# A change to a kernel

A Trainium2 kernel in Tile for eight cores. Each change is traced through the code before it is run; then its result is given, and at the end why.

## The inputs

From the reference program:

~~~python
D_MODEL = 1024
BATCH = 1
SEQ = 1024
DEPTH = 1
CHUNK = 64
MEM_TOKENS = 256
SSM_WIDTH = D_MODEL // 2
SSM_GROUP_CH = 16
SSM_GROUPS = SSM_WIDTH // SSM_GROUP_CH
SSM_STATE = 64
FOX_WIDTH = D_MODEL - SSM_WIDTH
FOX_HEAD_DIM = 64
FOX_HEADS = FOX_WIDTH // FOX_HEAD_DIM
Q_BLOCK = 128
IN_PROJ_COLS = SSM_WIDTH + 3 * FOX_WIDTH + FOX_HEADS
XA_HEADS = 4
XA_HEAD_DIM = D_MODEL // XA_HEADS
FFN_HIDDEN = int(math.ceil(8 * D_MODEL / 3 / 256) * 256)
RMS_EPS = 1e-6
NEG_INF = -1e30
DT_MIN = 1e-3
DT_MAX = 1e-1
kernel_name = "hybrid_s5_fox_memxattn_block"
~~~

The reference program's inputs, by name, type and shape, before any split over the cores:

~~~text
x: bfloat16 [1, 1024, 1024]
mem: bfloat16 [1, 256, 1024]
mix_pre_g: bfloat16 [1024]
w_in: bfloat16 [1024, 2056]
ssm_a_re: bfloat16 [32, 64]
ssm_a_im: bfloat16 [32, 64]
ssm_log_dt: bfloat16 [32]
ssm_b_re: bfloat16 [32, 64, 16]
ssm_b_im: bfloat16 [32, 64, 16]
ssm_c_re: bfloat16 [32, 16, 64]
ssm_c_im: bfloat16 [32, 16, 64]
ssm_d: bfloat16 [512]
ssm_glu_w: bfloat16 [512, 512]
ssm_glu_b: bfloat16 [512]
fox_f_bias: bfloat16 [8]
ssm_out_g: bfloat16 [512]
fox_out_g: bfloat16 [512]
w_out: bfloat16 [1024, 1024]
mix_post_g: bfloat16 [1024]
xa_pre_g: bfloat16 [1024]
mem_g: bfloat16 [1024]
xa_wq: bfloat16 [1024, 1024]
xa_wkv: bfloat16 [1024, 2048]
xa_wo: bfloat16 [1024, 1024]
xa_post_g: bfloat16 [1024]
ffn_pre_g: bfloat16 [1024]
w_gate: bfloat16 [1024, 2816]
w_up: bfloat16 [1024, 2816]
w_down: bfloat16 [2816, 1024]
ffn_post_g: bfloat16 [1024]
~~~

## The kernel

This version passes the check below. Parts that the changes do not touch are left out, as marked.

~~~python
import math
from contextlib import ExitStack
import concourse.bass as bass
import concourse.tile as tile
from concourse.libnrt import (PhysicalAddress, get_dma_mask_from_physical,
                              logical_to_physical_core_id)
from concourse import mybir
BF = mybir.dt.bfloat16
FH = mybir.dt.float16
F32 = mybir.dt.float32
ALU = mybir.AluOpType
ACT = mybir.ActivationFunctionType
AX = mybir.AxisListType
P = 128
TWO_PI = 6.2831845
MAGIC = 12582912.0
EPS = 1e-6
NCORES = 8
HID = 2816
def input_shard_spec():
    eight = ("core_a", "core_b", "hbm")
    four = ("core_a", "core_b")
    return {
        "mem": (None, "hbm", None),
# ... lines 25 to 36 left out
def bc(ap, axis, n):
    u = ap.unsqueeze(axis)
    shape = list(u.shape)
    shape[axis] = n
    return u.broadcast_to(shape)
# ... lines 42 to 45 left out
def _body(tc, ins, outs):
    nc = tc.nc
    V, S, G, T, Y = nc.vector, nc.scalar, nc.gpsimd, nc.tensor, nc.sync
# ... lines 49 to 51 left out
    with ctx:
        per = ctx.enter_context(tc.sbuf_pool(name="per", bufs=1))
        ps = ctx.enter_context(tc.psum_pool(name="ps", bufs=1))
        def bank(shape, dt=F32, name="bk"):
            return ps.tile(shape, dt, name=name, tag="s", bufs=3)
        def mbank(shape, dt=F32, name="mb"):
            return ps.tile(shape, dt, name=name, tag="m", bufs=1)
        def wide(shape, dt=F32, name="wd"):
            return ps.tile(shape, dt, name=name, tag="w", bufs=2)
        pidS = S.partition_id()
        pidY = Y.partition_id()
        ident = per.tile([P, P], BF, name="ident")
        idh = per.tile([P, P], FH, name="idh")
        idf = per.tile([P, P], F32, name="idf")
        wo_all = per.tile([P, 8, 1024], BF, name="wo_all", tag="wout")
        wos = wo_all[:, 0:4]
        wof = wo_all[:, 4:8]
        glw = per.tile([64, 8, 512], BF, name="glw", tag="glw")
        mnM = per.tile([P, 8, 1024], FH, name="mnM", tag="mnM")
        mnN = per.tile([P, 8, 1024], FH, name="mnN", tag="mnN")
        gt = per.tile([64, 8, P], FH, name="gt")
        fx = per.tile([P, 8, 64], FH, name="fx")
        xown = per.tile([P, 1024], BF, name="xown")
        g_mpost = per.tile([P, 1024], BF, name="g_mpost")
        g_xpost = per.tile([P, 1024], BF, name="g_xpost")
        g_fpost = per.tile([P, 1024], BF, name="g_fpost")
        gains = per.tile([P, 32], F32, name="gains")
        gmem, gxa, gffn = gains[:, 0:8], gains[:, 8:16], gains[:, 16:24]
        gso, gfo = gains[:, 24:28], gains[:, 28:32]
        glb = per.tile([1, 512], BF, name="glb")
        ones = per.tile([P, P], BF, name="ones")
        mhalf = per.tile([P, 8], F32, name="mhalf")
        coll = ctx.enter_context(ExitStack())
        early_stack = ExitStack()
        ea = early_stack.enter_context(tc.sbuf_pool(name="early", bufs=1))
        xp = early_stack.enter_context(tc.sbuf_pool(name="xp", bufs=1))
        wr = ea.tile([P, 8, 4, 64], BF, name="wr", tag="rot")
# ... lines 89 to 98 left out
        for i in range(4):
            xq.append(xp.tile([P, 2, 1024], BF, name=f"x{i}", offset=i * 4096))
# ... lines 101 to 105 left out
        def rstd_of(dst, ssq, n, eps):
            w = ssq.shape[1]
            tmp = per.tile([P, w], F32, name="ms", tag="ms", bufs=4)
            G.tensor_scalar(out=tmp[:], in0=ssq, scalar1=1.0 / n, scalar2=eps,
                            op0=ALU.mult, op1=ALU.add)
            G.tensor_tensor(out=dst, in0=tmp[:], in1=mhalf[:, 0:w], op=ALU.pow)
        def rstd_of2(dst, sa, sb, eps):
            tmp = per.tile([P, 1], F32, name="ms1", tag="ms", bufs=4)
            G.tensor_scalar(out=tmp[:], in0=sa, scalar1=sb, scalar2=eps,
                            op0=ALU.add, op1=ALU.add)
            G.tensor_tensor(out=dst, in0=tmp[:], in1=mhalf[:, 0:1], op=ALU.pow)
        def early(shape, dt, name, **kw):
            return ea.tile(shape, dt, name=name, **kw)
        def t2k(name):
            return ea.tile([P, 512], F32, name=name, tag="t2k", bufs=4)
        def frac_neg(dst, src, tmp):
            V.tensor_scalar(out=tmp, in0=src, scalar1=MAGIC, scalar2=None, op0=ALU.add)
# ... lines 123 to 134 left out
        G.memset(ident[:], 0.0)
        G.affine_select(out=ident[:], in_=ident[:], compare_op=ALU.not_equal, fill=1.0,
                        base=0, pattern=[[-1, P]], channel_multiplier=1)
        G.dma_start(out=row[:], in_=ins["ssm_log_dt"][:].unsqueeze(0))
        G.dma_start(out=par[:, 0:4], in_=ins["ssm_a_re"].rearrange("g n -> n g"))
        G.dma_start(out=par[:, 4:8], in_=ins["ssm_a_im"].rearrange("g n -> n g"))
        G.dma_start(out=par[:, 8:72].rearrange("p (g j) -> p g j", g=4),
                    in_=ins["ssm_b_re"].rearrange("g n j -> n g j"))
        G.dma_start(out=par[:, 72:136].rearrange("p (g j) -> p g j", g=4),
                    in_=ins["ssm_b_im"].rearrange("g n j -> n g j"))
# ... lines 145 to 147 left out
        G.dma_start(out=c_b[:, 0], in_=ins["ssm_c_re"].rearrange("g i n -> (g i) n"))
        G.dma_start(out=c_b[:, 1], in_=ins["ssm_c_im"].rearrange("g i n -> (g i) n"))
        ssx = early([P, 8], F32, "ssx")
        rsx = early([P, 8], F32, "rsx")
        xT = xp.tile([P, 8, 1024], BF, name="xT", offset=16384)
        rB = early([P, 2, 512], F32, "rB")
        qa = early([69, 1024], FH, "qa")
        ka = early([69, 1024], FH, "ka")
        uT = early([P, 1024], FH, "uT")
        vN = early([P, 8, 65], FH, "vN")
# ... lines 158 to 166 left out
        kc = early([P, 8, 5], FH, "kc")
        qc = early([P, 8, 5], FH, "qc")
# ... lines 169 to 179 left out
        V.tensor_scalar(out=dph2[:], in0=dph[:], scalar1=0.25, scalar2=None, op0=ALU.add)
        V.tensor_scalar(out=scl[:], in0=sgn[:], scalar1=-TWO_PI, scalar2=None, op0=ALU.mult)
        V.tensor_scalar(out=scl2[:], in0=sgn[:], scalar1=TWO_PI, scalar2=None, op0=ALU.mult)
        V.tensor_copy(out=idh[:], in_=ident[:])
        V.tensor_copy(out=idf[:], in_=ident[:])
        V.tensor_copy(out=idd[:], in_=bc(ident[0:64, 0:64], 1, 2))
# ... lines 186 to 189 left out
        gp = early([P, 4, 16, 16], BF, "gp")
        cm2 = early([P, 4, 8, 16], BF, "cm2")
        ex = early([P, 4, 15, 16], BF, "ex")
# ... lines 193 to 204 left out
        G.memset(gp[:, :, 0:7], 0.0)
        G.memset(ex[:], 0.0)
        V.memset(pin[:], 0.0)
        for k in range(8):
            V.tensor_copy(out=adiag[:, 7 - k], in_=ident[:, k * 16:(k + 1) * 16])
        for g in range(4):
            V.tensor_copy(out=pin[64:128, g, 7], in_=ident[64:128, 64 + g * 16:80 + g * 16])
        cc = coll.enter_context(tc.collective(
            replica_groups=groups, shared_outs=[mnM[:], mnN[:], gt[:], fx[:]], sems=4))
        sem_m, sem_n, sem_gt, sem_fx = cc.sems
        wAh = early([P, 8, P], FH, "wAh")
        wBh = early([P, 8, 64], FH, "wBh")
        wVh = early([P, 8, 65], FH, "wVh")
        gmix = early([P, 8], F32, "gmix")
        def square_x(tt):
            sq = per.tile([P, 1024], BF, name="sq", tag="sqj", bufs=2)
            S.activation(out=sq[:], in_=xt[tt], func=ACT.Square, accum_out=ssx[:, tt:tt + 1])
        def xpose(tt):
            tp = bank([P, 8, P], BF, "tp")
            for k in range(8):
                T.transpose(out=tp[:, k], in_=xt[tt][:, k * 128:(k + 1) * 128], identity=ident[:])
# ... lines 226 to 228 left out
        pab = [wide([P, 2, 512], F32, "pab") for _ in range(2)]
# ... lines 230 to 237 left out
        def passV(g):
            pv = bank([P, 4, 65], F32, "pv")
# ... lines 240 to 245 left out
        def stats_x(g):
            gs = slice(4 * g, 4 * g + 4)
            rstd_of(rsx[:, gs], ssx[:, gs], 1024, EPS)
        def rows_x(g):
            rbp = bank([P, 512], F32, "rbp")
            for j in range(4):
                T.matmul(out=rbp[:, j * 128:(j + 1) * 128], lhsT=bc(rsx[:, 4 * g + j], 1, P),
                         rhs=idf[:], start=True, stop=True)
            S.copy(out=rB[:, g], in_=rbp[:])
# ... lines 255 to 263 left out
        def evac_f(g, pv):
            gs = slice(4 * g, 4 * g + 4)
            V.tensor_tensor(out=fN[:, gs], in0=pv[:, :, 64], in1=rsx[:, gs], op=ALU.mult)
        def evac_v(g, pv):
            gs = slice(4 * g, 4 * g + 4)
            V.tensor_tensor(out=vN[:, gs, 0:64], in0=pv[:, :, 0:64], in1=bc(rsx[:, gs], 2, 64),
# ... lines 270 to 273 left out
        def warm(n):
            wp = mbank([P, 512], F32, "wp")
            for _ in range(n):
                T.matmul(out=wp[:], lhsT=ones[:], rhs=bc(ones[:], 1, 4), start=True, stop=True)
        def evac_vs(g, pv):
            for j in range(4):
                S.activation(out=vN[:, 4 * g + j, 0:64], in_=pv[:, j, 0:64], func=ACT.Copy,
                             scale=rsx[:, 4 * g + j:4 * g + j + 1])
# ... lines 282 to 300 left out
        rot = early([P, 2, 512], F32, "rott")
# ... lines 302 to 306 left out
        warm(6)
        pp = mbank([P, 140], F32, "pp")
# ... lines 309 to 323 left out
        mem = early([P, 1024], BF, "mem")
        wk = early([P, 8, 256], BF, "wk")
        wv = early([P, 8, 256], BF, "wv")
        wq = early([P, 8, 256], BF, "wq")
        wo = early([P, 2, 1024], BF, "wo")
        Y.dma_start(out=mem[:], in_=ins["mem"][0])
        Y.dma_start(out=wq[:], in_=ins["xa_wq"].rearrange("(k p) c -> p k c", p=P))
        wkv = ins["xa_wkv"].rearrange("(k p) c -> p k c", p=P)
        Y.dma_start(out=wk[:], in_=wkv[:, :, bass.ds((pidY // 2) * 256, 256)])
        Y.dma_start(out=wv[:], in_=wkv[:, :, bass.ds((pidY // 2) * 256 + 1024, 256)])
        Y.dma_start(out=wo[:], in_=ins["xa_wo"].rearrange("(k p) c -> p k c", p=P))
        Y.dma_start(out=glb[:], in_=ins["ssm_glu_b"][:].unsqueeze(0))
        Y.dma_start(out=glw[:], in_=ins["ssm_glu_w"].rearrange("(r p) c -> p r c", p=64))
# ... lines 337 to 344 left out
        wg0 = per.tile([P, 8, 512], BF, name="wg0")
        wu0 = per.tile([P, 8, 512], BF, name="wu0")
# ... lines 347 to 355 left out
        T.matmul(out=pp[:, 0:136], lhsT=idd[:].rearrange("p h n -> p (h n)"), rhs=par[:],
                 start=True, stop=True)
        T.matmul(out=pp[:, 136:140], lhsT=ones[0:1], rhs=row[:], start=True, stop=True)
        V.tensor_copy(out=prm[:, 0:140], in_=pp[:, 0:140])
        square_x(2)
        square_x(3)
        S.activation(out=dtt[:], in_=ldt, func=ACT.Exp)
# ... lines 363 to 365 left out
        V.tensor_mul(out=lam[:], in0=are, in1=dtt[:])
        V.scalar_tensor_tensor(out=th[:], in0=aim, scalar=1.0 / (2 * math.pi), in1=dtt[:],
                               op0=ALU.mult, op1=ALU.mult)
        V.tensor_tensor(out=rk3, in0=bc(lam[:], 2, 9), in1=bc(kk[:], 1, 4), op=ALU.mult)
        V.tensor_scalar(out=tmp4[:], in0=th[:], scalar1=MAGIC, scalar2=None, op0=ALU.add)
        tp5 = xpose(5)
        xevac(5, tp5)
        S.activation(out=rk[:], in_=rk[:], func=ACT.Exp)
        stats_x(0)
        G.tensor_tensor(out=den[:], in0=are, in1=are, op=ALU.mult)
        G.tensor_tensor(out=w4[:], in0=aim, in1=aim, op=ALU.mult)
        G.tensor_tensor(out=den[:], in0=den[:], in1=w4[:], op=ALU.add)
        G.memset(onf[:], 1.0)
        G.memset(tri[:], 1.0)
        G.affine_select(out=tri[:], in_=tri[:], compare_op=ALU.is_ge, fill=0.0, base=0,
                        pattern=[[1, P]], channel_multiplier=-1)
        gps = mbank([P, 8], BF, "gps")
        T.transpose(out=gps[:], in_=gmn[:], identity=ident[0:8, 0:8])
        V.tensor_copy(out=gmix[:], in_=gps[:])
        V.scalar_tensor_tensor(out=thn[:], in0=tmp4[:], scalar=MAGIC, in1=th[:],
                               op0=ALU.subtract, op1=ALU.subtract)
        tp6 = xpose(6)
        xevac(6, tp6)
        V.tensor_scalar(out=ph8[:], in0=thn[:], scalar1=-8.0, scalar2=None, op0=ALU.mult)
        V.tensor_scalar(out=th[:], in0=thn[:], scalar1=-1.0, scalar2=None, op0=ALU.mult)
        tp7 = xpose(7)
        V.scalar_tensor_tensor(out=wAh[:, :, 0:64], in0=wr[:, :, 1], scalar=0.125,
                               in1=bc(gmix[:], 2, 64), op0=ALU.mult, op1=ALU.mult)
        G.tensor_tensor(out=wAh[:, :, 64:128], in0=wr[:, :, 0], in1=bc(gmix[:], 2, 64), op=ALU.mult)
        V.tensor_scalar(out=tmp4[:], in0=ph8[:], scalar1=MAGIC, scalar2=None, op0=ALU.add)
        V.tensor_tensor(out=a0, in0=bc(th[:], 2, 9), in1=bc(kk[:], 1, 4), op=ALU.mult)
        xevac(7, tp7)
        V.scalar_tensor_tensor(out=phr[:], in0=tmp4[:], scalar=MAGIC, in1=ph8[:],
                               op0=ALU.subtract, op1=ALU.subtract)
        V.tensor_scalar(out=a1, in0=a0, scalar1=dph[:, 0:1], scalar2=None, op0=ALU.add)
        V.tensor_scalar(out=a0, in0=a0, scalar1=dph2[:, 0:1], scalar2=None, op0=ALU.add)
        V.tensor_scalar(out=arg[:, 2 * NA:2 * NA + 4], in0=th[:], scalar1=0.25, scalar2=None,
                        op0=ALU.add)
        V.tensor_copy(out=arg[:, 2 * NA + 4:2 * NA + 8], in_=th[:])
        frac_neg(sc[:], arg[:], argt[:])
        square_x(5)
        G.tensor_tensor(out=rot[:, 1].rearrange("p (g c) -> p g c", g=4), in0=bc(phr[:], 2, P),
                        in1=bc(ch[:], 1, 4), op=ALU.mult)
        G.tensor_tensor(out=wVh[:, :, 0:64], in0=wr[:, :, 3], in1=bc(gmix[:], 2, 64), op=ALU.mult)
        G.tensor_tensor(out=wVh[:, :, 64:65], in0=wf[:], in1=bc(gmix[:], 2, 1), op=ALU.mult)
        rows_x(0)
        passA(0)
        S.activation(out=sc[:], in_=sc[:], func=ACT.Sin, scale=-TWO_PI)
        rtm = t2k("rtm")
        rfr = t2k("rfr")
        rab = t2k("rab")
        V.tensor_scalar(out=rtm[:], in0=rot[:, 1], scalar1=MAGIC, scalar2=None, op0=ALU.add)
        V.scalar_tensor_tensor(out=rfr[:], in0=rtm[:], scalar=MAGIC, in1=rot[:, 1],
# ... lines 419 to 422 left out
        S.activation(out=rab[:], in_=rfr[:], func=ACT.Abs)
        S.activation(out=rot[:, 1], in_=rfr[:], func=ACT.Sin, scale=scl2[:, 0:1])
        S.activation(out=rot[:, 0], in_=rab[:], func=ACT.Sin, scale=-TWO_PI, bias=hpi[:, 0:1])
        G.tensor_copy(out=cdup[:], in_=bc(c_b[:], 2, 2))
        G.memset(mq[:], 0.0)
        G.affine_select(out=mq[:], in_=mq[:], compare_op=ALU.is_ge, fill=-1e30, base=0,
                        pattern=[[-1, P]], channel_multiplier=1)
        G.memset(mk[:], 0.0)
        G.affine_select(out=mk[:], in_=mk[:], compare_op=ALU.is_ge, fill=-1e30, base=0,
                        pattern=[[1, P]], channel_multiplier=-1)
        stats_x(1)
        us_ps = bank([P, 4, P], F32, "us_ps")
        u8 = uT[64:128].rearrange("p (c s) -> p s c", s=8)
        def us_sel(hf):
            cs = slice(64 * hf, 64 * hf + 64)
# ... lines 438 to 449 left out
        V.reciprocal(out=den[:], in_=den[:])
        V.tensor_mul(out=abr[:], in0=rk3[:, :, 1], in1=sc[:, 2 * NA:2 * NA + 4])
        V.tensor_mul(out=abi[:], in0=rk3[:, :, 1], in1=sc[:, 2 * NA + 4:2 * NA + 8])
        V.tensor_scalar(out=den[:], in0=den[:], scalar1=sgn[:, 0:1], scalar2=None, op0=ALU.mult)
        V.tensor_scalar(out=abr[:], in0=abr[:], scalar1=-1.0, scalar2=None, op0=ALU.add)
        V.tensor_mul(out=u4[:], in0=abi[:], in1=aim)
        V.tensor_mul(out=fim[:], in0=abi[:], in1=are)
        V.tensor_mul(out=fre[:], in0=abr[:], in1=are)
        V.tensor_mul(out=v4[:], in0=abr[:], in1=aim)
        V.tensor_mul(out=t2[:], in0=rk3, in1=sc[:, NA:2 * NA].rearrange("p (g k) -> p g k", g=4))
        V.tensor_add(out=fre[:], in0=fre[:], in1=u4[:])
        V.tensor_sub(out=fim[:], in0=fim[:], in1=v4[:])
        V.tensor_mul(out=t1[:], in0=rk3, in1=sc[:, 0:NA].rearrange("p (g k) -> p g k", g=4))
        V.tensor_mul(out=fre[:], in0=fre[:], in1=den[:])
        V.tensor_mul(out=fim[:], in0=fim[:], in1=den[:])
# ... lines 465 to 468 left out
        V.tensor_tensor(out=bbi[:], in0=bc(fre[:], 2, 16), in1=bim, op=ALU.mult)
        V.tensor_tensor(out=w64[:], in0=bc(fim[:], 2, 16), in1=bre, op=ALU.mult)
        V.tensor_tensor(out=bbr[:], in0=bc(fre[:], 2, 16), in1=bre, op=ALU.mult)
        V.tensor_tensor(out=u64[:], in0=bc(fim[:], 2, 16), in1=bim, op=ALU.mult)
        V.tensor_add(out=bbi[:], in0=bbi[:], in1=w64[:])
        V.tensor_sub(out=bbr[:], in0=bbr[:], in1=u64[:])
# ... lines 475 to 477 left out
        cps = mbank([P, 160], BF, "cps")
        for ri in range(2):
            T.transpose(out=cps[:, ri * 64:ri * 64 + 64], in_=cdup[:, ri].rearrange("p h n -> p (h n)"),
                        identity=ident[0:64, 0:64])
        T.transpose(out=cps[:, 128:160], in_=gn[:], identity=ident[0:32, 0:32])
        rows_x(1)
        S.copy(out=cT[:].rearrange("p r n -> p (r n)"), in_=cps[:, 0:128])
        S.copy(out=gains[:], in_=cps[:, 128:160])
        us_sel(0)
        hh = t2k("hh")
        hu = t2k("hu")
        hh4 = hh[:].rearrange("p (g k j) -> p g k j", g=4, k=8)
        hu4 = hu[:].rearrange("p (g k j) -> p g k j", g=4, k=8)
        hb = early([P, 4, P], BF, "hb")
        G.tensor_tensor(out=hu4, in0=bc(bbi[:], 2, 8), in1=bc(t2[:, :, 0:8], 3, 16), op=ALU.mult)
        V.tensor_tensor(out=hh4, in0=bc(bbr[:], 2, 8), in1=bc(t1[:, :, 0:8], 3, 16), op=ALU.mult)
        V.tensor_sub(out=hb[:].rearrange("p g c -> p (g c)"), in0=hh[:], in1=hu[:])
        cre = bc(cT[:, 0].rearrange("p (g i) -> p g i", g=4), 2, 9)
        cim = bc(cT[:, 1].rearrange("p (g i) -> p g i", g=4), 2, 9)
# ... lines 497 to 501 left out
        G.tensor_tensor(out=gb[:], in0=cim, in1=bc(t2[:], 3, 16), op=ALU.mult)
        G.tensor_tensor(out=wBh[:], in0=wr[:, :, 2], in1=bc(gmix[:], 2, 64), op=ALU.mult)
        G.tensor_copy(out=dec[:], in_=bc(rk3[:, :, 8], 2, P))
        G.memset(dec[:, :, 0:1], 0.0)
        V.tensor_copy(out=ex[:, :, 7], in_=hb[:, :, 0:16])
# ... lines 507 to 509 left out
        V.tensor_tensor(out=ga[:], in0=cre, in1=bc(t1[:], 3, 16), op=ALU.mult)
        hps = mbank([P, 4, P], BF, "hps")
        for g in range(4):
            T.transpose(out=hps[:, g], in_=hb[:, g], identity=ident[:])
        bm = early([P, 4, 192], BF, "bm")
        V.tensor_copy(out=bm[:, :, 0:128], in_=hps[:])
        S.copy(out=bm[:, :, 128:192], in_=hps[:, :, 0:64])
        us_sel(1)
        us = early([P, 4, P], FH, "us")
        S.copy(out=us[:], in_=us_ps[:])
        pd = mbank([P, 65], F32, "pd")
        T.matmul(out=pd[:], lhsT=ones[0:1], rhs=row2[:], start=True, stop=True)
        V.tensor_copy(out=prm[:, 140:205], in_=pd[:])
        nfb = early([P, 1], F32, "nfb")
        V.tensor_scalar(out=nfb[:], in0=fb, scalar1=-1.0, scalar2=None, op0=ALU.mult)
        dg = early([P, 4, P], BF, "dg")
        G.tensor_tensor(out=dg[:].rearrange("p g (t i) -> p g t i", t=8), in0=bc(adiag[:], 1, 4),
                        in1=bc(d_b.rearrange("p (g i) -> p g i", g=4), 2, 8), op=ALU.mult)
        V.tensor_sub(out=gp[:, :, 7:16], in0=ga[:], in1=gb[:])
        evac_q(0)
        G.tensor_tensor(out=gc[:, :, 1:9], in0=cre[:, :, 1:9], in1=bc(t2[:, :, 1:9], 3, 16), op=ALU.mult)
        G.tensor_tensor(out=gd[:, :, 1:9], in0=cim[:, :, 1:9], in1=bc(t1[:, :, 1:9], 3, 16), op=ALU.mult)
        G.tensor_tensor(out=gc[:, :, 1:9], in0=gc[:, :, 1:9], in1=gd[:, :, 1:9], op=ALU.add)
        G.tensor_scalar(out=cm2[:], in0=gc[:, :, 1:9], scalar1=scl[:, 0:1],
                        scalar2=1.0 / TWO_PI, op0=ALU.mult, op1=ALU.mult)
        G.memset(pot[:], 0.0)
        G.tensor_copy(out=pot[:, :, 3], in_=ident[:].rearrange("p (t i) -> p t i", t=8))
        w0 = bank([P, 512], F32, "w0")
        w1 = bank([P, 512], F32, "w1")
        for g in range(4):
            T.matmul(out=w0[:, g * 128:(g + 1) * 128], lhsT=bm[:, g, 0:128], rhs=us[:, g],
                     start=True, stop=True)
        for g in range(4):
            T.matmul(out=w1[:, g * 128:(g + 1) * 128], lhsT=bm[:, g, 64:192], rhs=us[:, g],
                     start=True, stop=True)
        pv1 = passV(1)
        ssm_ = early([P, 1], F32, "ssm_")
        rsm = early([P, 1], F32, "rsm")
        sq = per.tile([P, 1024], BF, name="sq", tag="sqj", bufs=2)
        S.activation(out=sq[:], in_=mem[:], func=ACT.Square, accum_out=ssm_[:])
        rstd_of(rsm[:], ssm_[:], 1024, EPS)
        preload(ACT.Softplus)
        z0 = t2k("z0")
        z1 = t2k("z1")
        zz = t2k("zz")
        nc0 = early([P, 8], F32, "nc0")
        lf = early([P, 8], F32, "lf")
        li = early([P, 8], F32, "li")
        V.tensor_tensor(out=z0[:], in0=w0[:], in1=rot[:, 0], op=ALU.mult)
        V.tensor_tensor(out=z1[:], in0=w1[:], in1=rot[:, 1], op=ALU.mult)
        evac_f(1, pv1)
# ... lines 561 to 573 stand in the diff
        V.tensor_sub(out=li[:], in0=li[:], in1=lf[:])
        cps2 = bank([P, 8], F32, "cps2")
        T.matmul(out=cps2[:], lhsT=tri[:], rhs=lf[:], start=True, stop=False)
        T.matmul(out=cps2[:], lhsT=onf[:], rhs=li[:], start=False, stop=True)
        evac_q(1)
        passB(0)
        V.tensor_scalar(out=nc0[:], in0=cps2[:], scalar1=1.0 / 32, scalar2=None, op0=ALU.mult)
        V.tensor_copy(out=kc[:, :, 2], in_=nc0[:])
        V.tensor_sub(out=nc0[:], in0=nc0[:], in1=kc[:, :, 2])
# ... lines 583 to 597 stand in the diff
        zs = early([P, 4, P], BF, "zs")
        evac_k(0)
        V.tensor_tensor(out=zc[:].rearrange("p g c -> p (g c)"), in0=zz[:], in1=rot[:, 0], op=ALU.mult)
        mx = early([P, 8], F32, "mx")
        fsend = xp.tile([P, 8, 64], FH, name="fsend", offset=30720)
        rs8 = early([P, 8], F32, "rs8")
        pts = {}
        sm0 = []
        sms = {}
        def smax(qt):
            n = (qt + 1) * 128
            if qt >= 4:
                sm = wide([P, 1024], F32, "sm")
            elif qt == 1:
                sm = sm0[0][:, 128:512]
            else:
                sm = bank([P, 512], F32, "sm")
                sm0.append(sm)
            for c0 in range(0, n, 512):
                cn = min(512, n - c0)
                last = c0 + cn == n
                T.matmul(out=sm[:, c0:c0 + cn], lhsT=qa[:, qt * 128:(qt + 1) * 128],
                         rhs=ka[:, c0:c0 + cn], start=True, stop=not last)
                if last:
                    T.matmul(out=sm[:, n - 128:n], lhsT=ident[:], rhs=mq[:], start=False,
                             stop=True)
            sms[qt] = sm
        def rmax(qt):
            V.reduce_max(out=mx[:, qt:qt + 1], in_=sms[qt][:, 0:(qt + 1) * 128], axis=AX.X)
        def qrows_v(hf):
            hs = slice(4 * hf, 4 * hf + 4)
            V.tensor_scalar(out=qc[:, hs, 0], in0=mx[:, hs], scalar1=-1.0 / 32, scalar2=None, op0=ALU.mult)
            V.scalar_tensor_tensor(out=qc[:, hs, 1], in0=mx[:, hs], scalar=-1.0 / 32, in1=qc[:, hs, 0],
                                   op0=ALU.mult, op1=ALU.subtract)
        def qrows(hf):
            qp = bank([P, 512], F32, "qp")
            for j in range(4):
                T.matmul(out=qp[64:69, j * 128:(j + 1) * 128], lhsT=qc[:, 4 * hf + j],
                         rhs=idh[:], start=True, stop=True)
            S.copy(out=qa[64:69, hf * 512:hf * 512 + 512], in_=qp[64:69])
        def scores(hf, kt):
            q0 = max(kt * 128, hf * 512)
            n = hf * 512 + 512 - q0
            diag = kt * 128 >= hf * 512
            st = bank([P, 512], F32, "st")
            T.matmul(out=st[:, 0:n], lhsT=ka[:, kt * 128:(kt + 1) * 128],
                     rhs=qa[:, q0:q0 + n], start=True, stop=not diag)
            if diag:
                T.matmul(out=st[:, 0:128], lhsT=ident[:], rhs=mk[:], start=False, stop=True)
            pt = xp.tile([P, 512], FH, name=f"pt{hf}_{kt}", offset=16384 + 1024 * (4 * hf + kt))
            S.activation(out=pt[:, 512 - n:512], in_=st[:, 0:n], func=ACT.Exp)
            pts[hf, kt] = pt
        def values(hf):
            hs = slice(4 * hf, 4 * hf + 4)
            ov = bank([P, 4, 65], F32, "ov")
            for j in range(4):
                qt = 4 * hf + j
                for kt in range(qt + 1):
                    T.matmul(out=ov[:, j], lhsT=pts[hf, kt][:, j * 128:(j + 1) * 128],
                             rhs=vN[:, kt], start=kt == 0, stop=kt == qt)
            V.reciprocal(out=rs8[:, hs], in_=ov[:, :, 64])
            V.tensor_tensor(out=fsend[:, hs], in0=ov[:, :, 0:64], in1=bc(rs8[:, hs], 2, 64),
                            op=ALU.mult)
        wqT = xp.tile([P, 2, 1024], FH, name="wqT", offset=0)
        def wq_t(dt):
# ... lines 663 to 669 stand in the diff
            go = bank([P, 4, P], F32, "go")
            for t in range(4 * hf, 4 * hf + 4):
                pf = pot[:, t].rearrange("p b i -> p (b i)")
# ... lines 673 to 679 stand in the diff
        def m_half(hf, ring):
            mp = ring([P, 4, P], F32, "mp")
            for j in range(4):
                k = 4 * hf + j
                for dt in range(2):
                    T.matmul(out=mp[:, j], lhsT=wqT[:, dt, k * 128:(k + 1) * 128],
                             rhs=kvT[:, dt], start=dt == 0, stop=dt == 1)
            V.tensor_tensor(out=mn[:, hf * 512:hf * 512 + 512].rearrange("p (j m) -> p j m", j=4),
                            in0=mp[:], in1=gB[:, hf], op=ALU.mult)
        def n_half(hf):
            np_ = bank([P, 512], F32, "np_")
            for dt in range(2):
                T.matmul(out=np_[:], lhsT=kvT[:, 2 + dt], rhs=wo[:, dt, hf * 512:hf * 512 + 512],
                         start=dt == 0, stop=dt == 1)
            S.activation(out=nn[:, hf * 512:hf * 512 + 512], in_=np_[:], func=ACT.Copy,
                         scale=rsm[:, 0:1])
        smax(0)
        smax(1)
        smax(2)
        smax(3)
        rmax(0)
        rmax(1)
        rmax(2)
        rmax(3)
        qrows_v(0)
# ... lines 705 to 743 stand in the diff
            T.matmul(out=yps[:, g, 1:128], lhsT=gp[:, g, 8:16].rearrange("p b i -> p (b i)"),
                     rhs=zc[:, g, 0:127], start=False, stop=False)
            T.matmul(out=yps[:, g, 1:128], lhsT=cm2[:, g].rearrange("p b i -> p (b i)"),
                     rhs=zs[:, g, 0:127], start=False, stop=True)
# ... lines 748 to 787 stand in the diff
        T.matmul(out=glp, lhsT=ones[0:1], rhs=glb[:], start=True, stop=False)
        for r in range(8):
            T.matmul(out=glp, lhsT=gt[:, r], rhs=glw[:, r], start=False, stop=r == 7)
        for r in range(8):
            T.matmul(out=gnp[:, r * 64:(r + 1) * 64], lhsT=gt[:, r], rhs=idh[0:64, 0:64],
# ... lines 793 to 803 stand in the diff
        ph = ctx.enter_context(tc.sbuf_pool(name="ph", bufs=1, reuse_waits="tile"))
        la = ctx.enter_context(tc.sbuf_pool(name="late", bufs=1, reuse_waits="tile"))
        off = 0
        loads = {}
        for i, (c0, cn) in list(enumerate(HC))[1:]:
            for lst, src, nm in ((wgc, wgd, "wg"), (wuc, wud, "wu")):
                t = la.tile([P, 8, cn], BF, name=f"{nm}{i}", offset=off)
                off += 16 * cn
                if len(lst) == 1 and nm == "wg":
                    G.memset(t[:, 0, 0:1], 0.0)
                loads[nm, i] = (t, src[:, :, c0:c0 + cn])
                lst.append(t)
        wdd = ins["w_down"].rearrange("(k p) c -> p k c", p=P)
        def load_gu(i):
            for nm in ("wg", "wu"):
                t, src = loads[nm, i]
                Y.dma_start(out=t[:], in_=src)
        def wd(kt):
            if kt < 8:
                return wd0[:, kt]
            if kt < 12:
# ... lines 825 to 866 stand in the diff
        wd3 = per.tile([P, 2, 1024], BF, name="wd3", tag="mnN")
        Y.dma_start(out=wd0[:, 0:4], in_=wdd[:, 0:4])
        load_gu(2)
        Y.dma_start(out=wd0[:, 4:8], in_=wdd[:, 4:8])
        load_gu(3)
        Y.dma_start(out=wd1[:], in_=wdd[:, 8:12])
        load_gu(4)
        load_gu(5)
        Y.dma_start(out=wd2[:, 0:4], in_=wdd[:, 12:16])
        Y.dma_start(out=wd2[:, 4:8], in_=wdd[:, 16:20])
        Y.dma_start(out=wd3[:], in_=wdd[:, 20:22])
        rst = ph.tile([P, 8], F32, name="rst")
        ss = ph.tile([P, 16], F32, name="ss")
        sse = ph.tile([P, 8], F32, name="sse")
        junk2 = ph.tile([P, 1], F32, name="junk2")
        def load_sqrt():
            S.activation(out=junk2[:], in_=mhalf[:, 0:1], func=ACT.Sqrt, scale=-1.0)
        sidx = [0]
        def postnorm(zsrc, res, gpost, name, out_dt=FH, pieces=((0, 512), (512, 1024)),
                     then=None, in_sbuf=False):
            i = sidx[0]
            sidx[0] += 1
            zg = [ph.tile([P, 512], F32, name="zg", tag=f"zg{hf}") for hf in range(2)]
            zs = [zsrc(hf) for hf in range(2)]
            for hf in range(2):
                sl = slice(hf * 512, hf * 512 + 512)
                z = zs[hf]
                sq = per.tile([P, 1024], BF, name="sq", tag="sqj", bufs=2)
                S.activation(out=sq[:, 0:512], in_=z, func=ACT.Square, scale=1.0 / 32,
                             accum_out=ss[:, 2 * i + hf:2 * i + hf + 1])
                eng = G if hf == 0 and in_sbuf else V
                eng.tensor_tensor(out=zg[hf][:], in0=z, in1=gpost[:, sl], op=ALU.mult)
                if hf == 0:
                    V.tensor_scalar(out=sse[:, i:i + 1], in0=ss[:, 2 * i:2 * i + 1], scalar1=EPS,
                                    scalar2=None, op0=ALU.add)
            rms = ph.tile([P, 1], F32, name="rms", tag="rms", bufs=2)
            S.activation(out=rms[:], in_=ss[:, 2 * i + 1:2 * i + 2], func=ACT.Sqrt,
                         bias=sse[:, i:i + 1])
            if then is not None:
                S.activation(out=junk2[:], in_=rms[:], func=then)
            V.reciprocal(out=rst[:, i:i + 1], in_=rms[:])
            xn = [ph.tile([P, b - a], out_dt, name=f"{name}_{a}") for a, b in pieces]
            for t, (a, b) in zip(xn, pieces):
# ... lines 910 to 920 stand in the diff
        def pre_transpose(xn, gain, name):
            i = sidx[0]
            sidx[0] += 1
            w = 4 if gain is None else 2
            hT = [ph.tile([P, w, P], FH, name=f"{name}{j}") for j in range(8 // w)]
            for hf in range(2):
                tp = bank([P, 4, P], FH, "tph")
                for j in range(4):
                    T.transpose(out=tp[:, j], in_=xn[hf][:, j * 128:(j + 1) * 128],
                                identity=idh[:])
                if gain is None:
                    V.tensor_copy(out=hT[hf][:], in_=tp[:])
                else:
                    for j in (2 * hf, 2 * hf + 1):
                        V.tensor_tensor(out=hT[j][:], in0=tp[:, 2 * (j % 2):2 * (j % 2) + 2],
                                        in1=bc(gain[:, 2 * j:2 * j + 2], 2, P), op=ALU.mult)
                sq = per.tile([P, 1024], BF, name="sq", tag="sqj", bufs=2)
                S.activation(out=sq[:, 0:512], in_=xn[hf][:], func=ACT.Square, scale=1.0 / 32,
                             accum_out=ss[:, 2 * i + hf:2 * i + hf + 1])
            rstd_of2(rst[:, i:i + 1], ss[:, 2 * i:2 * i + 1], ss[:, 2 * i + 1:2 * i + 2], EPS)
            return (lambda k: hT[k // w][:, k % w]), rst[:, i:i + 1]
        h2T, rs_h2 = pre_transpose(x1, None, "h2T")
        scp = ph.tile([P, 1], F32, name="scp")
        V.tensor_scalar(out=scp[:], in0=rs_h2, scalar1=1.0 / 16.0, scalar2=None, op0=ALU.mult)
        scn = ph.tile([P, 1], F32, name="scn")
        V.tensor_scalar(out=scn[:], in0=rs_h2, scalar1=-1.0 / 16.0, scalar2=None, op0=ALU.mult)
        sx = [ring([P, 256], F32, "sx") for ring in (wide, wide, mbank, bank)]
        mv = mnM[:].rearrange("p r (k m) -> p k r m", k=8)
        ox = [bank([P, 512], F32, "ox") for _ in range(2)]
        xs = [ph.tile([P, 4], F32, name=f"xs{h}") for h in range(4)]
        pa_ = [ph.tile([P, 256], FH, name=f"pa{h}") for h in range(4)]
        pxT = [ph.tile([P, 2, P], FH, name=f"pxT{h}") for h in range(4)]
        ptp = {}
        def xscore(h):
# ... lines 955 to 960 left out
            S.activation(out=pa_[h][:], in_=sx[h][:], func=ACT.Exp, scale=scp[:, 0:1],
                         bias=xs[h][:, 1:2], accum_out=xs[h][:, 2:3])
# ... lines 963 to 966 left out
        def xflip(h):
            ptp[h] = (mbank if h == 2 else wide)([P, 2, P], FH, "ptp")
            for j in range(2):
                T.transpose(out=ptp[h][:, j], in_=pa_[h][:, j * 128:(j + 1) * 128],
                            identity=idh[:])
# ... lines 972 to 995 left out
        warm(9)
# ... lines 997 to 1000 left out
        dn = [wide([P, 512], F32, "dn") for _ in range(2)]
# ... lines 1002 to 1010 left out
        rB3 = ph.tile([P, P], F32, name="rB3")
        def proj(w, cn, name):
            ps_ = bank([P, 4, P], F32, name)
# ... lines 1014 to 1018 left out
        for i, (c0, cn) in enumerate(HC):
            nt = cn // 128
            gp_ = proj(wgc[i], cn, "gp_")
            if i == 0:
                rbp = mbank([P, P], F32, "rbp")
                T.matmul(out=rbp[:], lhsT=bc(rs_h3[:, 0], 1, P), rhs=idf[:], start=True, stop=True)
                V.tensor_copy(out=rB3[:], in_=rbp[:])
            up_ = proj(wuc[i], cn, "up_")
            gs = ph.tile([P, 4, P], F32, name="gs", tag="gs", bufs=2)
            V.tensor_tensor(out=gs[:, 0:nt], in0=gp_[:, 0:nt], in1=bc(rB3[:], 1, nt), op=ALU.mult)
            sl_ = ph.tile([P, 4, P], BF, name="sl_", tag="sl_", bufs=2)
            S.activation(out=sl_[:, 0:nt], in_=gs[:, 0:nt], func=ACT.Silu)
            us = ph.tile([P, 4, P], F32, name="usc", tag="usc", bufs=1)
            V.tensor_tensor(out=us[:, 0:nt], in0=up_[:, 0:nt], in1=bc(rB3[:], 1, nt), op=ALU.mult)
            hidT = ph.tile([P, 4, P], BF, name="hidT", tag="hidT", bufs=2)
# ... lines 1034 to 1037 left out
            if i == 2:
                ga = [la.tile([P, 8, n], BF, name=f"ga{o}", offset=16 * o)
# ... lines 1040 to 1050 left out
        with tc.collective(replica_groups=groups, shared_outs=[g[:] for g in ga], sems=6) as c2:
            for arm in tc.SwitchCoreId([mybir.EngineType.Pool], n=512):
# ... lines 1053 to 1055 left out
                if r == 0:
# ... lines 1057 to 1062 left out
                    for i in range(3):
                        c2.wait_inc(c2.sems[2 * i], got[0], acquire=[ga[i][:, 0:4]])
                        c2.wait_inc(c2.sems[2 * i + 1], got[1], acquire=[ga[i][:, 4:8]])
                else:
                    for i in range(3):
                        c2.remote_dma(ga[i][:, r], x3[i][:], remote_sem=c2.sems[2 * i + r // 4],
# ... lines 1069 to 1075 left out
~~~

## The check

Each version is built for the chip and then run in the instruction-level simulator with its race detector on. The run must end, and the outputs must be finite and agree with the reference within bounds. A version can fail by a data race, a semaphore race, a deadlock, NaN or inf, wrong values, a read of memory that it has not written, or a refusal by the build. The simulator fills memory that was never written with NaN and refuses most reads of bytes that still belong to an earlier tile. Tile gives a tile its slot at its first write; tiles of one tag take their slots in the order in which the code first writes them, while other ready work may be reordered; a deadlock over slots is found when the kernel is built.

## Change 1, to the kernel above

~~~diff
--- before.py
+++ after.py
@@ -561,13 +561,16 @@
         S.activation(out=lf[:], in_=fN[:], func=ACT.Softplus, scale=-1.0, bias=nfb[:, 0:1])
         evac_vs(1, pv1)
         preload(ACT.Gelu_apprx_tanh)
-        memT = xp.tile([P, 8, P], FH, name="memT", offset=4096)
-        mtp = mbank([P, 8, P], BF, "mtp")
-        for k in range(8):
-            T.transpose(out=mtp[:, k], in_=mem[:, k * 128:(k + 1) * 128], identity=ident[:])
-        def memt(lo, hi):
-            for k in range(lo, hi):
-                S.activation(out=memT[:, k], in_=mtp[:, k], func=ACT.Copy, scale=gmem[:, k:k + 1])
+        tz = mbank([P, 4, P], F32, "tz")
+        def toeplitz(g):
+            exf = ex[:, g].rearrange("p b j -> p (b j)")
+            gpf = gp[:, g].rearrange("p b i -> p (b i)")
+            T.matmul(out=tz[:, g], lhsT=ident[:], rhs=dg[:, g], start=True, stop=False)
+            for k in range(8):
+                T.matmul(out=tz[:, g], lhsT=exf[:, (7 - k) * 16:(7 - k) * 16 + 128],
+                         rhs=gpf[:, k * 16:k * 16 + 128], start=False, stop=k == 7)
+        toeplitz(0)
+        toeplitz(1)
         V.tensor_add(out=z0[:], in0=z0[:], in1=z1[:])
         V.tensor_tensor_scan(out=li[:], data0=o8[:], data1=lf[:], initial=0.0, op0=ALU.mult,
                              op1=ALU.add)
@@ -583,15 +586,17 @@
         V.tensor_copy(out=kc[:, :, 3], in_=nc0[:])
         V.tensor_sub(out=nc0[:], in0=nc0[:], in1=kc[:, :, 3])
         V.tensor_copy(out=kc[:, :, 4], in_=nc0[:])
-        memt(0, 3)
         kp = [bank([P, 512], F32, "kp") for _ in range(2)]
         for hf in range(2):
             for j in range(4):
                 T.matmul(out=kp[hf][64:69, j * 128:(j + 1) * 128], lhsT=kc[:, 4 * hf + j],
                          rhs=idh[:], start=True, stop=True)
+        toeplitz(2)
+        toeplitz(3)
         S.copy(out=ka[64:69, 0:512], in_=kp[0][64:69])
         S.copy(out=ka[64:69, 512:1024], in_=kp[1][64:69])
-        memt(3, 8)
+        tzs = early([P, 4, P], BF, "tzs")
+        S.copy(out=tzs[:], in_=tz[:])
         V.tensor_tensor_scan(out=zz[:], data0=dec[:].rearrange("p g c -> p (g c)"), data1=z0[:],
                              initial=0.0, op0=ALU.mult, op1=ALU.add)
         zc = early([P, 4, P], BF, "zc")
@@ -663,7 +668,8 @@
             wtp = mbank([P, 8, P], BF, "wtp")
             for k in range(8):
                 T.transpose(out=wtp[:, k], in_=wq[:, k, dt * 128:(dt + 1) * 128], identity=ident[:])
-            S.copy(out=wqT[:, dt].rearrange("p (k q) -> p k q", k=8), in_=wtp[:])
+            (S.copy if dt == 0 else V.tensor_copy)(
+                out=wqT[:, dt].rearrange("p (k q) -> p k q", k=8), in_=wtp[:])
         gT = xp.tile([64, 1024], FH, name="gT", offset=28672)
         g8 = gT[:].rearrange("p (c t) -> p t c", t=8)
         def unselect(hf):
@@ -673,7 +679,7 @@
                 for g in range(4):
                     T.matmul(out=go[0:64, t - 4 * hf], lhsT=pf[:, (3 - g) * 16:(3 - g) * 16 + 64],
                              rhs=ygl[:, g], start=g == 0, stop=g == 3)
-            V.tensor_copy(out=g8[:, 4 * hf:4 * hf + 4], in_=go[0:64])
+            S.copy(out=g8[:, 4 * hf:4 * hf + 4], in_=go[0:64])
         kvT = xp.tile([P, 4, P], FH, name="kvT", offset=6144)
         mn = xp.tile([P, 1024], FH, name="mn", offset=8192)
         nn = xp.tile([P, 1024], FH, name="nn", offset=10240)
@@ -705,39 +711,7 @@
         V.tensor_tensor(out=zs[:].rearrange("p g c -> p (g c)"), in0=zz[:], in1=rot[:, 1], op=ALU.mult)
         passB(1)
         evac_k(1)
-        smax(4)
-        smax(5)
-        rmax(4)
-        rmax(5)
-        wq_t(0)
-        tz = bank([P, 4, P], F32, "tz")
-        def toeplitz(g):
-            exf = ex[:, g].rearrange("p b j -> p (b j)")
-            gpf = gp[:, g].rearrange("p b i -> p (b i)")
-            T.matmul(out=tz[:, g], lhsT=ident[:], rhs=dg[:, g], start=True, stop=False)
-            for k in range(8):
-                T.matmul(out=tz[:, g], lhsT=exf[:, (7 - k) * 16:(7 - k) * 16 + 128],
-                         rhs=gpf[:, k * 16:k * 16 + 128], start=False, stop=k == 7)
-        toeplitz(0)
-        smax(6)
-        rmax(6)
-        toeplitz(1)
-        smax(7)
-        rmax(7)
-        qrows_v(1)
-        toeplitz(2)
-        toeplitz(3)
-        tzs = early([P, 4, P], BF, "tzs")
-        S.copy(out=tzs[:], in_=tz[:])
-        rbm = mbank([P, P], F32, "rbm")
-        T.matmul(out=rbm[:], lhsT=bc(rsm[:, 0], 1, P), rhs=idf[:], start=True, stop=True)
-        rbs = early([P, P], F32, "rbs")
-        S.copy(out=rbs[:], in_=rbm[:])
-        gB = early([P, 2, 4, P], F32, "gB", tag="rot")
-        G.tensor_tensor(out=gB[:].rearrange("p a b m -> p (a b) m"), in0=bc(rbs[:], 1, 8),
-                        in1=bc(gxa, 2, P), op=ALU.mult)
         qrows(0)
-        wq_t(1)
         yps = bank([P, 4, P], F32, "yps")
         for g in range(4):
             T.matmul(out=yps[:, g], lhsT=tzs[:, g], rhs=us[:, g], start=True, stop=False)
@@ -748,40 +722,50 @@
         ygl = early([P, 4, P], FH, "ygl")
         S.activation(out=ygl[:], in_=yps[:], func=ACT.Gelu_apprx_tanh)
         preload(ACT.Exp)
+        smax(4)
+        smax(5)
+        rmax(4)
+        rmax(5)
+        wq_t(0)
+        smax(6)
+        rmax(6)
+        unselect(0)
+        smax(7)
+        rmax(7)
+        qrows_v(1)
         scores(0, 0)
         scores(0, 1)
-        unselect(0)
-        qrows(1)
-        scores(0, 2)
-        scores(0, 3)
-        scores(1, 0)
-        scores(1, 1)
+        rbm = mbank([P, P], F32, "rbm")
+        T.matmul(out=rbm[:], lhsT=bc(rsm[:, 0], 1, P), rhs=idf[:], start=True, stop=True)
+        rbs = early([P, P], F32, "rbs")
+        S.copy(out=rbs[:], in_=rbm[:])
+        gB = early([P, 2, 4, P], F32, "gB", tag="rot")
+        G.tensor_tensor(out=gB[:].rearrange("p a b m -> p (a b) m"), in0=bc(rbs[:], 1, 8),
+                        in1=bc(gxa, 2, P), op=ALU.mult)
         unselect(1)
         cc.remote_dma_broadcast_einops(gt[:], gT[:], remote_sem=sem_gt,
                                        rearrange="R p (S t) -> S p R t")
+        scores(0, 2)
+        scores(0, 3)
+        wq_t(1)
+        qrows(1)
+        scores(1, 0)
+        scores(1, 1)
+        values(0)
+        memT = xp.tile([P, 8, P], FH, name="memT", offset=4096)
+        mtp = mbank([P, 8, P], BF, "mtp")
+        for k in range(8):
+            T.transpose(out=mtp[:, k], in_=mem[:, k * 128:(k + 1) * 128], identity=ident[:])
+        V.tensor_tensor(out=memT[:], in0=mtp[:], in1=bc(gmem, 2, P), op=ALU.mult)
         scores(1, 2)
-        values(0)
         scores(1, 3)
-        kvp = mbank([P, 4, P], F32, "kvp")
-        def kv_mm(i, w):
-            for dt in range(2):
-                for k in range(8):
-                    T.matmul(out=kvp[:, 2 * i + dt], lhsT=w[:, k, dt * 128:(dt + 1) * 128],
-                             rhs=memT[:, k], start=k == 0, stop=k == 7)
         scores(1, 4)
         scores(1, 5)
-        kv_mm(0, wk)
         scores(1, 6)
         scores(1, 7)
         values(1)
         cc.remote_dma_broadcast_einops(fx[:], fsend[:], remote_sem=sem_fx,
                                        rearrange="R p S c -> S p R c")
-        V.tensor_copy(out=kvT[:, 0:2], in_=kvp[:, 0:2])
-        kv_mm(1, wv)
-        m_half(0, bank)
-        m_half(1, bank)
-        cc.remote_dma_broadcast_einops(mnM[:], mn[:], remote_sem=sem_m, repeat="R p c -> S p R c")
-        V.tensor_copy(out=kvT[:, 2:4], in_=kvp[:, 2:4])
         cc.wait_inc(sem_gt, 16, acquire=[gt[:]])
         glpw = wide([P, 2, 512], F32, "glpw")
         glp, gnp = glpw[:, 0], glpw[:, 1]
@@ -793,11 +777,59 @@
                      start=True, stop=True)
         sg = per.tile([P, 512], BF, name="sg")
         S.activation(out=sg[:], in_=glp, func=ACT.Tanh, scale=0.5)
+        kvp = mbank([P, 4, P], F32, "kvp")
+        def kv_mm(i, w):
+            for dt in range(2):
+                for k in range(8):
+                    T.matmul(out=kvp[:, 2 * i + dt], lhsT=w[:, k, dt * 128:(dt + 1) * 128],
+                             rhs=memT[:, k], start=k == 0, stop=k == 7)
+        kv_mm(0, wk)
+        V.tensor_copy(out=kvT[:, 0:2], in_=kvp[:, 0:2])
+        kv_mm(1, wv)
+        m_half(0, bank)
+        m_half(1, bank)
+        cc.remote_dma_broadcast_einops(mnM[:], mn[:], remote_sem=sem_m, repeat="R p c -> S p R c")
+        V.tensor_copy(out=kvT[:, 2:4], in_=kvp[:, 2:4])
         cc.wait_inc(sem_fx, 16, acquire=[fx[:]])
+        cc.wait_inc(sem_m, 16, acquire=[mnM[:]])
+        st2 = early([P, 2], F32, "st2")
+        rr2 = per.tile([P, 2], F32, name="rr2")
+        ys = early([P, 512], FH, "ys", tag="hb")
+        V.scalar_tensor_tensor(out=ys[:], in0=sg[:], scalar=1.0, in1=gnp, op0=ALU.add, op1=ALU.mult)
+        ytp = bank([P, 4, P], FH, "ytp")
+        for k in range(4):
+            T.transpose(out=ytp[:, k], in_=ys[:, k * 128:(k + 1) * 128], identity=idh[:])
+        ysT = early([P, 4, P], FH, "ysT", tag="dg")
+        V.tensor_tensor(out=ysT[:], in0=ytp[:], in1=bc(gso, 2, P), op=ALU.mult)
+        sq = per.tile([P, 1024], BF, name="sq", tag="sqj", bufs=2)
+        S.activation(out=sq[:, 0:512], in_=ys[:], func=ACT.Square, accum_out=st2[:, 0:1])
+        rstd_of(rr2[:, 0:1], st2[:, 0:1], 512, 4 * EPS)
+        zA = [t2k(f"zA{hf}") for hf in range(2)]
+        fxf = fx[:].rearrange("p r c -> p (r c)")
+        ftp = mbank([P, 4, P], FH, "ftp")
+        for k in range(4):
+            T.transpose(out=ftp[:, k], in_=fxf[:, k * 128:(k + 1) * 128], identity=idh[:])
+        fT = early([P, 4, P], FH, "fT", tag="zc")
+        V.tensor_tensor(out=fT[:], in0=ftp[:], in1=bc(gfo, 2, P), op=ALU.mult)
+        sq = per.tile([P, 1024], BF, name="sq", tag="sqj", bufs=2)
+        S.activation(out=sq[:, 0:512], in_=fxf, func=ACT.Square, accum_out=st2[:, 1:2])
+        rstd_of(rr2[:, 1:2], st2[:, 1:2], 512, EPS)
+        pA = [wide([P, 512], F32, "pA") for _ in range(2)]
+        for hf in range(2):
+            for k in range(4):
+                T.matmul(out=pA[hf][:], lhsT=ysT[:, k],
+                         rhs=wos[:, k, hf * 512:hf * 512 + 512], start=k == 0, stop=k == 3)
+        for hf in range(2):
+            S.activation(out=zA[hf][:], in_=pA[hf][:],
+                         func=ACT.Copy, scale=rr2[:, 0:1])
+        pB = [bank([P, 512], F32, "pB") for _ in range(2)]
+        for hf in range(2):
+            for k in range(4):
+                T.matmul(out=pB[hf][:], lhsT=fT[:, k],
+                         rhs=wof[:, k, hf * 512:hf * 512 + 512], start=k == 0, stop=k == 3)
         n_half(0)
         n_half(1)
         cc.remote_dma_broadcast_einops(mnN[:], nn[:], remote_sem=sem_n, repeat="R p c -> S p R c")
-        cc.wait_inc(sem_m, 16, acquire=[mnM[:]])
         cc.wait_inc(sem_n, 16, acquire=[mnN[:]])
         coll.close()
         early_stack.close()
@@ -825,42 +857,7 @@
                 return wd1[:, kt - 8]
             return wd2[:, kt - 12] if kt < 20 else wd3[:, kt - 20]
         load_gu(1)
-        st2 = ph.tile([P, 2], F32, name="st2")
-        rr2 = ph.tile([P, 2], F32, name="rr2")
-        ys = ph.tile([P, 512], FH, name="ys")
-        V.scalar_tensor_tensor(out=ys[:], in0=sg[:], scalar=1.0, in1=gnp, op0=ALU.add, op1=ALU.mult)
-        ytp = bank([P, 4, P], FH, "ytp")
-        for k in range(4):
-            T.transpose(out=ytp[:, k], in_=ys[:, k * 128:(k + 1) * 128], identity=idh[:])
-        ysT = ph.tile([P, 4, P], FH, name="ysT")
-        V.tensor_tensor(out=ysT[:], in0=ytp[:], in1=bc(gso, 2, P), op=ALU.mult)
-        sq = per.tile([P, 1024], BF, name="sq", tag="sqj", bufs=2)
-        S.activation(out=sq[:, 0:512], in_=ys[:], func=ACT.Square, accum_out=st2[:, 0:1])
-        rstd_of(rr2[:, 0:1], st2[:, 0:1], 512, 4 * EPS)
-        zA = ph.tile([P, 1024], F32, name="zA")
-        fxf = fx[:].rearrange("p r c -> p (r c)")
-        ftp = mbank([P, 4, P], FH, "ftp")
-        for k in range(4):
-            T.transpose(out=ftp[:, k], in_=fxf[:, k * 128:(k + 1) * 128], identity=idh[:])
-        fT = ph.tile([P, 4, P], FH, name="fT")
-        V.tensor_tensor(out=fT[:], in0=ftp[:], in1=bc(gfo, 2, P), op=ALU.mult)
-        sq = per.tile([P, 1024], BF, name="sq", tag="sqj", bufs=2)
-        S.activation(out=sq[:, 0:512], in_=fxf, func=ACT.Square, accum_out=st2[:, 1:2])
-        rstd_of(rr2[:, 1:2], st2[:, 1:2], 512, EPS)
-        pA = [wide([P, 512], F32, "pA") for _ in range(2)]
-        for hf in range(2):
-            for k in range(4):
-                T.matmul(out=pA[hf][:], lhsT=ysT[:, k],
-                         rhs=wos[:, k, hf * 512:hf * 512 + 512], start=k == 0, stop=k == 3)
-        for hf in range(2):
-            S.activation(out=zA[:, hf * 512:hf * 512 + 512], in_=pA[hf][:],
-                         func=ACT.Copy, scale=rr2[:, 0:1])
-        pB = [bank([P, 512], F32, "pB") for _ in range(2)]
-        for hf in range(2):
-            for k in range(4):
-                T.matmul(out=pB[hf][:], lhsT=fT[:, k],
-                         rhs=wof[:, k, hf * 512:hf * 512 + 512], start=k == 0, stop=k == 3)
-        warm(13)
+        warm(8)
         wd0 = per.tile([P, 8, 1024], BF, name="wd0", tag="wout")
         wd1 = per.tile([P, 4, 1024], BF, name="wd1", tag="glw")
         wd2 = per.tile([P, 8, 1024], BF, name="wd2", tag="mnM")
@@ -910,11 +907,11 @@
                 V.scalar_tensor_tensor(out=t[:], in0=zg[a // 512][:, a % 512:a % 512 + b - a], scalar=rst[:, i:i + 1],
                                        in1=res(a, b), op0=ALU.mult, op1=ALU.add)
             return xn
+        zB = [ph.tile([P, 512], F32, name=f"zB{hf}") for hf in range(2)]
         def z1(hf):
-            sl = slice(hf * 512, hf * 512 + 512)
-            V.scalar_tensor_tensor(out=zA[:, sl], in0=pB[hf][:], scalar=rr2[:, 1:2], in1=zA[:, sl],
+            V.scalar_tensor_tensor(out=zB[hf][:], in0=pB[hf][:], scalar=rr2[:, 1:2], in1=zA[hf][:],
                                    op0=ALU.mult, op1=ALU.add)
-            return zA[:, sl]
+            return zB[hf][:]
         load_sqrt()
         x1 = postnorm(z1, lambda a, b: xown[:, a:b], g_mpost, "x1",
                       then=ACT.Exp, in_sbuf=True)
~~~

### Trace

1. The hunks, in order.
 - Hunk 1: `memT`/`mtp`/`memt` leave; `tz = mbank(...)` and `toeplitz(0)`, `(1)` enter (PSUM tag "m", one slot).
 - Hunk 2: `memt` calls leave; `toeplitz(2)`, `(3)` and the `tzs` copy enter.
 - Hunk 3: the second `wq_t` copy moves to V.
 - Hunk 4: `unselect` evacuates on S.
 - Hunk 5: smax(4) to smax(7), `wq_t`, the old `tz`, `rbm` and `gB` leave this place.
 - Hunk 6: those blocks return after the gelu, in a new order; `memT` is made after `values(0)`, by one V multiply; the kv, m and M-broadcast block leaves.
 - Hunk 7: that block returns after `sg`; `ys`, `ysT`, `fT`, `zA`, `pA` and `pB` come before the closes; `sem_m` is awaited before the N broadcast.
 - Hunk 8: the old copy leaves `ph`; `warm(13)` becomes `warm(8)`.
 - Hunk 9: `zB` in `ph`; `z1` reads `zA[hf]`.

2. Operands of the early `toeplitz`. `dg` is written by G before `evac_q(0)`. `gp[:, :, 0:7]` is zeroed and `V.tensor_sub(out=gp[:, :, 7:16]...` stands above. `ex` gets a memset and `ex[:, :, 7]` from `hb`. All writers precede hunk 1 in program order, so the reads have data.

3. Accumulation in `tz`. It is 4*128*4 = 2048 bytes, one bank. Could the `start` for g=1 spoil g=0? The Trainium skill's PSUM page says `first_mm` clears bits, not data, over the bank. Group 0 has taken all nine of its matmuls by then; likewise 1 before 2 and 2 before 3. The `kp` and `cps2` matmuls between lie in other banks. Finished sums keep their data.

4. Tag "m", one slot. Printed order: `pd`, `tz`, `wtp`(0), `rbm`, `wtp`(1), `mtp`, `kvp`, `ftp`, `wp`. Each must be free before the next is first written. `tz` ends at `S.copy(out=tzs[:]...`, before `wq_t(0)`. `wtp`(0) ends with an S copy, `rbm` with `S.copy(out=rbs...`, `wtp`(1) with a V copy, `mtp` with the V multiply. `kvp` ends with `V.tensor_copy(out=kvT[:, 2:4]...` before `ftp`. No holder needs a later "m" tile for its last read.

5. Tag "s", three slots. `smax(0)` to `smax(3)` use three, since qt=1 lies inside the first. `qp` waits on rmax(0) and rmax(1), which precede `qrows_v(0)`. `yps` and `go` follow; `yps` ends at the gelu, `go` at the S copy. At the end `pB` holds two slots until `z1`; `np_` goes twice through the third, the second waiting for the S evacuation of the first. No other `bank` is written before `z1`; `pre_transpose` comes after. This fits.

6. Tag "w", two slots of two banks; 3 + 1 + 4 = 8 banks. smax(4) to smax(7) alternate, each freed by its rmax. `glpw` takes one. `pA[0]` takes the other; `pA[1]` needs `glpw` released, whose last reads are `sg` (S) and `ys` (V). Neither needs `pA`, so the chain moves.

7. Values in `qa`. `smax(4)` to `smax(7)` now run after `qrows(0)`, and read all 69 rows. `qrows(0)` writes columns 0:512; smax(4) reads 512:640 and smax(7) 896:1024. `qrows(1)`, writing 512:1024, still follows smax(7) and `qrows_v(1)`. `scores(0, ...)` uses only columns below 512, so maxima and scores are the same.

8. Bytes in `xp`. `memT` takes 4096 to 6144, `kvT` 6144 to 7168, `mn` 8192, `nn` 10240, `wqT` 0 to 4096: disjoint. `gT` takes 28672 to 30720 and the last `pt` ends at 16384 + 12*1024 = 28672. `fsend` starts at 30720. No overlap between live tiles.

9. New tags. `ys` under "hb" is 1024 bytes, as `hb` (4*128*2); `hb` is last read printed by `T.transpose(out=hps...` and by the `ex` copy. `ysT` under "dg" follows `toeplitz(3)`; `fT` under "zc" follows `yps`. `gB` under "rot" is 4096 bytes like `wr`, whose last printed read builds `wBh`. "t2k" has four slots; the two for `zA` come after `hh`, `hu`, `z0`, `z1`, `zz`, all read by then.

10. Operands. `memT` on V reads one PSUM tensor, `mtp`, and the SBUF `gmem`. `ysT` and `fT` do likewise; `ys` reads `sg` in SBUF and `gnp` in PSUM. S reads `go` into SBUF. At most one PSUM tensor input each, as the PSUM page demands of VectorE.

11. Collective waits. Each core sends gt, fx and M before waiting for M, and sends N afterwards. Does any M sender need something behind the M wait? `mn` needs `kvT`, `wqT` and `gB`; G makes `gB` before the gt wait. So every core reaches its M send without another's N. Each semaphore has one broadcast and one wait of 16. `fx` is read after its acquiring wait.

12. `zA` comes from `early`, yet `z1` reads `in1=zA[hf][:]` after `early_stack.close()`, when `ph` and `la` cover that space. Could a load land first? `load_gu(1)` and others are traced before `z1`. Tile makes a release per tile that depends on all accessors, and schedules when the context exits, so the late `z1` read counts. The new pools say `reuse_waits="tile"`: an overlapping tile waits for the old tile's release. The internals of that option are not printed, which leaves residual risk.

13. Could this waiting form a cycle? A load over `zA` waits for both `z1` calls; these need `pB`, `rr2`, `zA`, `zB`. `rr2` is made by G before the `G.memset` on `wg1`, and lives in `per`. No input of `z1` comes from a Y load behind the closes. G's multiply for `zg[0]` comes after `z1`. The remaining danger is `zB` lying on `zA`, so that `z1(0)` would wait for `z1(1)`.

14. Placement. `zB` comes after `rst`, `ss`, `sse`, `junk2`, hence near the start of `ph`: within about 4.5 KiB of its base. If pools stack, `early` begins there with `wr` (4096 bytes), and before the first printed `t2k` come `rB`, `qa`, `ka`, `uT`, `gp`, `wk`, `wv`, `wq`, `wo` and more, over 25 KiB. `zB` would then fall on `wr`/`gB` and its neighbours, not on `zA`; the exact layout is not printed.

15. Space. `ph` loses `ys`, `ysT`, `fT` (3 KiB) and trades `zA` for `zB`; `early` and `per` gain a few bytes. `warm(8)` only warms.

16. Weighing: slots, banks, semaphores and values close. The riskiest new access is the read of `zA` after the close; the per-tile release and `reuse_waits="tile"` close it as far as the printed lines go. A failure there would be a stale read or a slot deadlock. The forecast is a pass, with that reservation.

Verdict before the run: it passes the check (chance of passing: 64 in 100).

### Result

The version deadlocked.

~~~text
concourse.bass_interp.DeadlockException: Deadlock detected!
Core 0, ins I-1205, BassTilePoolBoundary (release boundary of pool early) from kernel.py::835 deadlocked waiting for instruction I-1262, InstTensorScalarPtr from kernel.py::912 to complete in instruction I-1205
Core 0, ins I-1205, BassTilePoolBoundary (release boundary of pool early) from kernel.py::835 deadlocked waiting for instruction I-1261, InstTensorScalarPtr from kernel.py::912 to complete in instruction I-1205
Core 0, ins I-1205, BassTilePoolBoundary (release boundary of pool early) from kernel.py::835 deadlocked waiting for instruction I-3986, BassTileRelease from test.py::544 to start in instruction I-1205
Core 0, ins I-1205, BassTilePoolBoundary (release boundary of pool early) from kernel.py::835 deadlocked waiting for instruction I-3987, BassTileRelease from test.py::544 to start in instruction I-1205
Core 0, ins I-1206, BassTilePoolBoundary (alloc boundary of pool ph) from kernel.py::836 deadlocked waiting for instruction I-1205, BassTilePoolBoundary (release boundary of pool early) from kernel.py::835 to start in instruction I-1206
Core 0, ins I-1209, BassTilePoolBoundary (alloc boundary of pool late) from kernel.py::837 deadlocked waiting for instruction I-1205, BassTilePoolBoundary (release boundary of pool early) from kernel.py::835 to start in instruction I-1209
Core 0, ins I-1213, InstMemset from kernel.py::845 deadlocked waiting for instruction I-1209, BassTilePoolBoundary (alloc boundary of pool late) from kernel.py::837 to complete in instruction I-1213
Core 0, ins I-1223, InstDMACopy from kernel.py::852 deadlocked waiting for instruction I-1213, InstMemset from kernel.py::845 to complete in instruction I-1223
Core 0, ins I-1223, InstD
~~~

## Trying a fix

The release boundary of `early` (I-1205, line 835) waits for I-1261 and I-1262 at line 912, the two `z1` calls, and for releases I-3986 and I-3987, likely those of `zA`. Line 912 reads `zA[hf]`, which the change moved into `early`, but writes `zB[hf]` in `ph`. The alloc boundary of `ph` (I-1206, line 836) waits for I-1205, so the cycle closes whatever bytes `zB` gets. `late` (I-1209), the memset (line 845) and the load (line 852) merely queue behind; the message is cut at I-1223. A repair must finish all reads of `zA` without touching `ph`, and carry the sum across. `pB` already crosses in the persistent `ps` pool, so adding in place there before the close needs no SBUF bytes. GpSimd cannot read PSUM, hence `in_sbuf=True` goes. No other printed `early` tile is read behind the close.

~~~diff
--- before.py
+++ after.py
@@ -828,4 +828,7 @@
                 T.matmul(out=pB[hf][:], lhsT=fT[:, k],
                          rhs=wof[:, k, hf * 512:hf * 512 + 512], start=k == 0, stop=k == 3)
+        for hf in range(2):
+            V.scalar_tensor_tensor(out=pB[hf][:], in0=pB[hf][:], scalar=rr2[:, 1:2], in1=zA[hf][:],
+                                   op0=ALU.mult, op1=ALU.add)
         n_half(0)
         n_half(1)
@@ -908,12 +911,9 @@
                                        in1=res(a, b), op0=ALU.mult, op1=ALU.add)
             return xn
-        zB = [ph.tile([P, 512], F32, name=f"zB{hf}") for hf in range(2)]
         def z1(hf):
-            V.scalar_tensor_tensor(out=zB[hf][:], in0=pB[hf][:], scalar=rr2[:, 1:2], in1=zA[hf][:],
-                                   op0=ALU.mult, op1=ALU.add)
-            return zB[hf][:]
+            return pB[hf][:]
         load_sqrt()
         x1 = postnorm(z1, lambda a, b: xown[:, a:b], g_mpost, "x1",
-                      then=ACT.Exp, in_sbuf=True)
+                      then=ACT.Exp)
         def pre_transpose(xn, gain, name):
             i = sidx[0]
~~~

The additions read `pB`, `zA` and `rr2` and write only `pB`, so `early` can be released before `ph` opens. Each has one PSUM tensor input and a 4-byte output. `pB` keeps two of the three "s" slots until `postnorm` has read it; `np_` passes through the third and `tph` comes later. Tile orders the S and V accesses to one bank. A fault hidden behind the deadlock, or an effect of the left-out lines, is the remaining risk. Chance of passing: 83 in 100.

The patched version passed the check.

The run confirms the cure: the cycle is gone and no second fault showed, though the patched version was not run on a chip. The two hunks were not tested apart. Given up are `zB` and GpSimd's multiply for `zg[0]`, now on VectorE and, like the Square, reading PSUM; two "s" slots stay held until `postnorm` has read them. The sentence "A repair must finish all reads of `zA` without touching `ph`" is too strict: it holds only while `zA` stays in `early`. With `zA` in `per`, `z1` could stay behind the close and write `zB`, if the unprinted space allows; that was not run.

## Why change 1 failed

The rule, from the message: a pool opened over a closed one waits at its boundary for every access to the closed pool's tiles, and `reuse_waits="tile"` did not remove that. The link from `z1` to the opening of `ph` is not in the shown part of the message; it follows from `zB = [ph.tile(...)]`. Before the change `zA` was itself a `ph` tile, and `z1` read only `pB`, `rr2` and `zA`, none of them in `early`.

On a chip. The build stops while the instructions are being ordered, so no program exists and nothing reaches a chip.

The trace in hindsight. Step 13 asked the right question and closed it wrongly: "The remaining danger is `zB` lying on `zA`". It listed `zB` among the needs of `z1`, and steps 1 and 14 place `zB` in `ph`, but it never asked what the opening of `ph` itself waits for. Step 12 had assumed that "an overlapping tile waits for the old tile's release", tile by tile, and called the internals unprinted. Step 14 then compared addresses, which do not decide: the boundary stands for the whole pool.

The printed order showed the danger: `early_stack.close()`, then `ph` opened, then an instruction with `in1=zA[hf][:]` from the old pool and `out=zB[hf][:]` in the new one. The patched version does that addition before the close, and its output lies in neither pool.

Step 16 did name a slot deadlock at this access, but only as a reservation. It was wrong to hold that "the per-tile release and `reuse_waits="tile"` close it as far as the printed lines go": the printed lines already have `z1` tie the two pools together.

To carry over. When a tile is moved into a pool that closes earlier, find every access to it after the close; if such an instruction also touches a tile of a pool opened over the closed one, or waits through other instructions for one that does, the release boundary and the alloc boundary wait on each other, whatever the addresses of the two tiles within their pools.
